# A change to a kernel

A Trainium2 kernel in raw Bass. Each change is traced through the code before it is run; then its result is given, and at the end why.

## The inputs

From the reference program:

~~~python
D_MODEL = 1024
BATCH = 1
SEQ = 256
DEPTH = 2
N_A = DEPTH // 2
N_B = DEPTH - N_A
M_HEADS = 4
M_DQK = 128
M_DV = D_MODEL // M_HEADS
M_CHUNK = 64
M_SPLITS = [M_HEADS * M_DQK, 2 * M_HEADS * M_DQK, 2 * M_HEADS * M_DQK + M_HEADS * M_DV,
            2 * M_HEADS * M_DQK + 2 * M_HEADS * M_DV, 2 * M_HEADS * M_DQK + 2 * M_HEADS * M_DV + M_HEADS]
M_IN = 2 * M_HEADS * M_DQK + 2 * M_HEADS * M_DV + 2 * M_HEADS
A_HEADS = 8
A_DH = D_MODEL // A_HEADS
ROT_DIM = A_DH // 4
ROPE_THETA = 500000.0
MOBA_BLOCK = 256
MOBA_TOPK = 3
Q_BLOCK = 128
D_FF = 2816
CONV_W = 3
EPS = 1e-6
D_CONV = 512
CONV_WIDTH = 31
N_HEADS = 8
D_HEAD_OUT = 64
D_ATTN = N_HEADS * D_HEAD_OUT
D_MIX = D_CONV + D_ATTN
Q_LORA = 256
KV_LORA = 128
N_IDX_HEADS = 8
D_IDX = 64
TOPK_MAX = 256
N_BUCKETS = 32
MAX_DISTANCE = 128
SPLIT_SIZES = (D_CONV, D_CONV, D_CONV, Q_LORA, KV_LORA, D_IDX, N_IDX_HEADS, D_ATTN)
D_IN_PROJ = sum(SPLIT_SIZES)
_drawn_inputs = setup_inputs
def setup_inputs(seed=0):
    out = dict(first_inputs(seed))
    for name, value in second_inputs(seed + 1).items():
        if name != "x":
            out[name + "_2"] = value
    return out
def setup_inputs(seed=0):
    import zlib
    import numpy as np
    out = dict(_drawn_inputs(seed))
    spreads = {}
    factors = {'kv_norm': 3.752,
     'k_norm': 4.663,
     'b_norm': 5.331,
     'b_q_norm': 4.8,
     'f_conv_b': 2.697,
     'conv_b_2': 3.037,
     'conv_ln_b_2': 4.277,
     'conv_ln_g_2': 2.87,
     'q_norm_g_2': 3.891,
     'kv_norm_g_2': 4.371,
     'g_post_2': 2.717}
    for name, (base, spread) in spreads.items():
        noise = np.random.default_rng([zlib.crc32(name.encode()), seed]).standard_normal(out[name].shape)
        drawn = base * np.exp(spread * noise) if base else spread * noise
        out[name] = __import__('jax').numpy.asarray(drawn.astype(out[name].dtype))
    for name, factor in factors.items():
        out[name] = (out[name] * factor).astype(out[name].dtype)
    return out
~~~

## The kernel

This version passes the check below. Parts that the changes do not touch are left out, as marked.

~~~python
from contextlib import ExitStack
import numpy as np
import concourse.bass as bass
from concourse import mybir
F32 = mybir.dt.float32
ALU = mybir.AluOpType
ACT = mybir.ActivationFunctionType
AX = mybir.AxisListType
P = 128
T = 256
TB = T // P
D = 1024
DC = D // P
EPS = 1e-6
# ... lines 15 to 20 left out
DEPTH = 2
# ... lines 22 to 42 left out
NCOL = -(-_n // P) * P
# ... lines 44 to 92 left out
def model(nc, I, out):
    with ExitStack() as ctx:
# ... lines 95 to 97 left out
        def S(name):
            if name not in sems:
                sems[name] = ctx.enter_context(nc.semaphore(name))
            return sems[name]
# ... lines 102 to 104 left out
        hT = sb("hT", [P, DC, T])
# ... lines 106 to 108 left out
        cols = sb("cols", [P, NCOL])
# ... lines 110 to 115 left out
        sml = sb("sml", [P, 192])
        mod = sb("mod", [P, DEPTH, 24])
        cact = sb("cact", [P, 8])
        pb = [ctx.enter_context(nc.psum_tensor(f"bank{i}", [P, 512], F32)) for i in range(8)]
        def W(a, b):
            return work[:, a:b]
        def pc(name, w, at=0):
# ... lines 123 to 128 left out
        ident = pc("ident", P)
# ... lines 130 to 132 left out
        m_v = three(W(2048, 4096), TB)
        m_o = three(W(4096, 6144), DC)
        m_num = three(W(6144, 8192), DC)
        m_gw = W(8192, 8704).rearrange("p (k n) -> p k n", k=DC)
        m_e = [W(8704 + 384 * i, 9088 + 384 * i) for i in range(2)]
        m_pt = [W(9472 + 384 * i, 9856 + 384 * i) for i in range(2)]
        m_y = xg
# ... lines 140 to 145 stand in the diff
        a_norm_cols = sml[:, 181:189]
        a_xq = three(W(0, 2048), DC)
        a_qT = three(W(0, 2048), 8)
        a_kt, a_qt = three(W(2048, 4096), TB), three(W(4096, 6144), TB)
        a_v = three(W(6144, 8192), TB)
# ... lines 151 to 153 left out
        a_rot = [W(10240 + 256 * i, 10496 + 256 * i).rearrange("p (b h d) -> p b h d", b=TB, h=8)
# ... lines 155 to 172 left out
        y_rows = x_rows
# ... lines 174 to 191 left out
        b_kvt = three(W(1792, 2048), TB)
# ... lines 193 to 198 left out
        b_sg = three(W(9348, 9860), 2)
        b_oT = three(W(10240, 12288), 8)
# ... lines 201 to 206 stand in the diff
        diag = three(ms[:, 0:T], TB)
        def cut(w, c, n=256):
# ... lines 209 to 219 left out
        def slot(n):
            return ring[:, place(n), :]
# ... lines 222 to 225 left out
        x_s = ring[:, 3, :].rearrange("p (k n) -> p k n", k=DC)
        t_x = [sq[:, 2 * i:2 * i + 2, :].rearrange("p a b -> p (a b)").rearrange("p (k n) -> p k n", k=4)
# ... lines 228 to 233 stand in the diff
        loads += [[(slot8(n), cut(I["b_w_q"][0], 256 * (n - 20)))] for n in range(20, 24)]
        loads += [[(slot8(n), cut(I["w_kv"], D + 256 * (n - 24)))] for n in range(24, 28)]
        loads += [[(slot8(n), cut(I["b_w_o"][0], 256 * (n - 28)))] for n in range(28, 32)]
        O_VAL, O_GATE, O_GC, O_CQ, O_KV, O_GA = 0, 512, 1024, 1536, 1792, 1992
        for l in range(DEPTH):
# ... lines 239 to 255 left out
        ring_count, before = [], []
# ... lines 257 to 263 left out
        def product(eng, n):
            eng.wait_ge(S("product"), n + 1)
        MIX_BANK = ((6, 7), (4, 5))
        X, CQ, KV, MEAN, VAR, OUT = range(6)
        def sums(l, i):
            return 4 + 4 * l + (0, 1, None, 2, 3)[i] + 1
        def sums_on_pe(l, i):
            return 4 + 5 * l + i + 1
# ... lines 272 to 278 stand in the diff
            def load(n):
                if before[n] is not None:
                    product(sp, before[n])
                for dst, src in loads[n]:
                    sp.dma_start(dst, src).then_inc(S(f"ring{place(n)}"), 16)
            def load_up(f, i, par, first=False):
                up = I["f_w_up"][f].rearrange("(k p) n -> p k n", p=P)
                if not first:
                    sp.wait_ge(S("up_done"), FF_STEPS * f + i - 1)
                for j, c in enumerate((i * 256, D_FF + i * 256)):
                    sp.dma_start(fring[:, par, j, :].rearrange("p (k n) -> p k n", k=8),
                                 up[:, :, bass.ds(c, 256)]).then_inc(S(f"f_up{par}"), 16)
            def load_down(f, i, par, first=False):
                down = I["f_w_down"][f].rearrange("(k p) n -> p k n", p=P)
                if not first:
                    sp.wait_ge(S("down_done"), FF_STEPS * f + i - 1)
                sp.dma_start(fring[:, par, 2, :].rearrange("p (k n) -> p k n", k=2),
                             down[:, bass.ds(2 * i, 2), :]).then_inc(S(f"f_down{par}"), 16)
            def load_ada(l, k):
                src = I["w_ada_2"][l].rearrange("(k p) n -> p k n", p=P)
                for half in range(2):
                    sp.wait_ge(S("ada_free"), 2 * (8 * l + k) + half + 1)
                    sp.dma_start(f_ada[:, half, :].unsqueeze(1),
                                 src[:, bass.ds(k, 1), 1536 * half:1536 * half + 1536])\
                        .then_inc(S(f"ada{half}"), 16)
            def ffn_loads(f):
                sp.wait_ge(S("up_done"), FF_STEPS * f + 1)
# ... lines 306 to 312 left out
            sp.wait_ge(S("x_in"), 32)
            for n in range(RING):
                if n == 2:
                    sp.wait_ge(S("param_in"), 16 * len(PIECES))
# ... lines 317 to 322 left out
            sp.wait_ge(S("rows_out"), 16)
            row = 3 * P + 1
            sp.dma_start(bass.AP(skewed, 0, [[row, P], [P * row, 8], [1, 3 * P]]),
                         bass.AP(scratch, 0, [[0, P], [3 * P, 8], [1, 3 * P]])).then_inc(S("bias_skewed"), 16)
            ffn_loads(0)
            sp.wait_ge(S("up_done"), FF_STEPS)
# ... lines 329 to 336 left out
            sp.wait_ge(S("up_done"), 2 * FF_STEPS)
            for n in range(36, 40):
                load(n)
            sp.wait_ge(S("bias_skewed"), 16)
            for dst, at, wide in ((biasT[:, :, 0:P], 2 * P - 1, P), (biasT[:, :, P:DIAG], P - 1, T)):
                sp.dma_start(dst, bass.AP(skewed, at, [[3 * P, P], [P * row, 8], [1, wide]])).then_inc(S("bias_in"), 16)
            sp.wait_ge(S("down_done"), 2 * FF_STEPS)
            for l in range(DEPTH):
                if l > 0:
                    sp.wait_ge(S("uv_done"), 3 * l)
                sp.dma_start(w_qidx, I["w_qidx_2"][l].rearrange("(k p) n -> p k n", p=P))\
                    .then_inc(S("small_in"), 16)
# ... lines 349 to 359 stand in the diff
            nc.gpsimd.memset(ones[:, :], 1.0).then_inc(S("ones_set"), 1)
            nc.gpsimd.memset(sml[:, 180:181], EPS).then_inc(S("ones_set"), 1)
# ... lines 362 to 364 left out
        def _(act):
            done = [0]
            def link(ins):
                done[0] = done[0] + 1
                ins.then_inc(S("act_step"), 1)
# ... lines 370 to 375 left out
            def guess(nn, tmp, dst):
                if nn >= 1:
                    act.wait_ge(S("rstd_done"), nn)
                nc.scalar.activation(dst, tmp, ACT.Exp, scale=-0.5).then_inc(S("guess_done"), 1)
            roots_of_ms = [0]
            def root_of_ms(nn, src, tmp, dst):
                roots_of_ms[0] += 1
                act.wait_ge(S("ms_done"), roots_of_ms[0])
                if nn >= 1:
                    act.wait_ge(S("rstd_done"), nn)
                after(link(nc.scalar.activation(tmp, src, ACT.Ln)))
                guess(nn, tmp, dst)
            def root(nn, sums_done, logs_done, bank, size, at=0):
                act.wait_ge(S("ss_done"), sums_done)
                if nn >= 1:
                    act.wait_ge(S("rstd_done"), nn)
# ... lines 392 to 395 left out
            def squares(k):
                tables(LN_EXP)
                for m in range(4):
                    act.wait_ge(S("h_ready"), 4 * k + m + 1)
                    nc.scalar.activation(sq[:, 2 * m:2 * m + 2, :], hT[:, 2 * m:2 * m + 2, :],
                                         ACT.Square).then_inc(S("sq_done"), 1)
            act.dma_start(ident, I["consts"][:, 0:P]).then_inc(S("ident_in"), 16)
# ... lines 403 to 434 left out
            nc.scalar.activation(cols[:, 0:512], pb[4][:, :], ACT.Copy).then_inc(S("cols_done"), 1)
# ... lines 436 to 448 left out
            for s in range(4):
# ... lines 450 to 452 left out
                for b in range(TB):
                    nc.scalar.activation(m_v[:, b, 256 * s:256 * s + 256], pb[(6 + s) % 8][:, 256 * b:256 * b + 256],
                                         ACT.Copy, scale=rcol[:, b:b + 1]).then_inc(S("m_v_out"), 1)
# ... lines 456 to 467 left out
            def numer(h):
                act.wait_ge(S("m_num_done"), h + 1)
                bank = pb[h % 2][:, :].rearrange("p (a b) -> p a b", a=2)
                nc.scalar.activation(m_num[:, 2 * h:2 * h + 2, :], bank, ACT.Copy).then_inc(S("m_num_out"), 1)
# ... lines 472 to 486 left out
            def ffn(f):
                def step(g, i, par, plain=False):
                    if not plain:
                        for c in range(2):
                            act.wait_ge(S("up_three"), 2 * (g - 1 - f) + c + 1)
                            nc.scalar.activation(f_p1[c], pb[4 + 2 * c][:, 0:P], ACT.Copy).then_inc(S("p1_out"), 1)
# ... lines 493 to 520 left out
            def rows_out(s):
                product(act, 16 + s)
                dst = (a_kt, a_qt, a_v)[s // 4]
                for b in range(TB):
                    c = 256 * (s % 4)
                    nc.scalar.activation(dst[:, b, c:c + 256], pb[banks[s]][:, 256 * b:256 * b + 256],
                                         ACT.Copy, scale=rcol[:, b:b + 1]).then_inc(S("tok_out"), 1)
# ... lines 528 to 546 left out
            for i, dst in ((0, a_kT), (1, a_qT)):
                for m in range(4):
                    act.wait_ge(S("a_turned"), 4 * i + m + 1)
                    nc.scalar.activation(dst[:, 2 * m:2 * m + 2, :],
                                         three(pb[(5, 6, 7, 0, 1, 2, 3, 4)[4 * i + m]][:, :], 2),
                                         ACT.Copy, scale=sml[:, 128 + i:129 + i]).then_inc(S("turn_out"), 1)
# ... lines 553 to 583 left out
            def attend(l):
                tables(LN_EXP)
                for n in range(10):
                    if 1 <= n < 9:
                        h = 8 * (1 + l) + n - 1
                        act.wait_ge(S("recip_done"), 8 * l + n)
                        for b, (x, y) in enumerate(((0, P), (P, DIAG))):
                            at = 144 + 2 * ((n - 1) % 2) + b
                            ins = nc.scalar.activation(p_sb[(n - 1) % 2][:, x:y], p_sb[(n - 1) % 2][:, x:y], ACT.Copy,
                                                       scale=sml[:, at:at + 1])
                        ins.then_inc(S("p_ready"), 1)
# ... lines 595 to 618 left out
            def layer(l):
                tables(LN_EXP)
                for m in range(4):
                    act.wait_ge(S("h_ready"), 4 * (4 + l) + m + 1)
                    nc.scalar.activation(xr[:, 2 * m + 1, 0:T], hT[:, 2 * m + 1, :], ACT.Copy,
                                         scale=gains[l][0][:, 2 * m + 1:2 * m + 2]).then_inc(S("xr_odd"), 1)
                    nc.scalar.activation(sq[:, 2 * m:2 * m + 2, :], hT[:, 2 * m:2 * m + 2, :],
                                         ACT.Square).then_inc(S("sq_done"), 1)
                root(root_no(l, X), sums_on_pe(l, X), logs(l, X), pb[7][:, 0:T], D)
                def shift(k):
                    act.wait_ge(S("xn_done"), 8 * l + k + 1)
                    nc.scalar.activation(xg[:, k, :], xg[:, k, :], ACT.Identity, bias=mod[:, l, k:k + 1])\
                        .then_inc(S("xs_done"), 1)
                def tap0(c):
                    act.wait_ge(S("glu_done"), 4 * l + c + 1)
                    if l > 0:
                        act.wait_ge(S("yn_done"), l)
# ... lines 636 to 641 stand in the diff
                    nc.scalar.activation(b_sg[:, c, :], b_gv[:, 2 * c, 0:T], ACT.Sigmoid,
                                         bias=b_gv[:, 2 * c, T:T + 1]).then_inc(S("glu_gate"), 1)
                    if c == 0:
                        shift(0)
                        shift(1)
                    tap0(c)
# ... lines 648 to 653 stand in the diff
                nc.scalar.activation(sq[:, 0:2, :], bank, ACT.Square).then_inc(S("cq_out"), 1)
                nc.scalar.activation(b_cq, bank, ACT.Copy).then_inc(S("cq_out"), 1)
                root(root_no(l, CQ), sums_on_pe(l, CQ), logs(l, CQ), pb[6][:, 0:T], 256)
                product(act, 35 + 16 * l)
                nc.scalar.activation(sq[:, 2, :], pb[5][:, 0:T], ACT.Square).then_inc(S("cq_out"), 1)
                nc.scalar.activation(b_kv, pb[5][:, 0:T], ACT.Copy).then_inc(S("cq_out"), 1)
                nc.scalar.activation(b_kidx[0:64, :], pb[5][0:64, T:2 * T], ACT.Copy).then_inc(S("cq_out"), 1)
                nc.scalar.activation(widx_row[64:72, :], pb[5][64:72, T:2 * T], ACT.Copy)\
# ... lines 662 to 664 left out
                root(root_no(l, KV), sums_on_pe(l, KV), logs(l, KV), pb[6][:, 0:T], 128, at=T)
# ... lines 666 to 679 left out
                nc.scalar.activation(b_kvt, three(pb[5][:, 0:T], 2), ACT.Copy).then_inc(S("kvt_out"), 1)
# ... lines 681 to 691 left out
                for m in range(2):
                    product(act, 39 + 16 * l + m)
# ... lines 694 to 698 left out
                root(root_no(l, VAR), sums_on_pe(l, VAR), logs(l, VAR), pb[3][:, 0:T], D_CONV)
# ... lines 700 to 702 left out
                    nc.scalar.activation(b_z[:, c, :], b_z[:, c, :], ACT.Silu,
                                         bias=col("conv_ln_b_2", 4 * l + c)).then_inc(S("zs_done"), 1)
# ... lines 705 to 712 stand in the diff
                            product(act, 45 + 16 * l + 2 * j)
                        bank = pb[MIX_BANK[j][b]][:, :]
# ... lines 715 to 730 stand in the diff
            def feat(n, bank, x, w=None, nk=DC, chunks=2, at=0, x_ready=None, last_of_slot=True):
                w = slot8(n) if w is None else w
                arrived(pe, n)
                for c in range(chunks):
                    for k in range(nk):
                        if c == 0 and x_ready is not None:
                            x_ready(k)
                        last = mm(bank[:, T * c:T * (c + 1)], w[:, k, at + P * c:at + P * (c + 1)], x[:, k, :],
                                  start=(k == 0), stop=(k == nk - 1))
                return last.then_inc(S("product"), 1) if last_of_slot else last
            def token(n, bank, x, x_ready=None):
# ... lines 742 to 748 left out
                last.then_inc(S("product"), 1)
            def ss(n, bank, src=None):
                pe.wait_ge(S("sum_done"), n)
                mm(bank, ones[:, 0:P], sq[:, 0, :] if src is None else src, start=True, stop=True).then_inc(S("ss_done"), 1)
# ... lines 753 to 767 left out
            nc.tensor.transpose(pb[7][:, 0:8], a_norm_rows, ident[0:8, 0:8]).then_inc(S("a_norm_turned"), 1)
# ... lines 769 to 788 left out
            pe.wait_ge(S("rstd_done"), 1)
# ... lines 790 to 856 left out
            pe.wait_ge(S("rstd_done"), 2)
# ... lines 858 to 980 left out
            pe.wait_ge(S("rstd_done"), 4)
# ... lines 982 to 1005 left out
            def values(n):
                if n < 8:
                    i, b, half = n // 4, n // 2 % 2, n % 2
# ... lines 1009 to 1017 left out
                    if n % 4 == 3:
                        last.then_inc(S("product"), 1)
# ... lines 1020 to 1026 left out
                    pe.wait_ge(S("o_out"), 8)
                feat(28 + m, pb[m], a_oT)
            ffn(1, 3)
# ... lines 1030 to 1035 stand in the diff
                    for c in range(2):
                        if i == 1:
                            pe.wait_ge(S("glu_done"), 4 * l + c + 1)
                        for k in range(DC):
                            if i == 0 and c == 0:
# ... lines 1041 to 1052 stand in the diff
                            last = mm(pb[1 + 2 * c][:, 0:wide], slot8(load + 1)[:, k, P * c:P * (c + 1)], x[:, k, :],
                                      start=(k == 0), stop=(k == DC - 1))
                        last.then_inc(S("gate_half" if c == 0 else "product"), 1)
                def kv_sum():
                    pe.wait_ge(S("cq_out"), 6 * l + 6)
                    pe.wait_ge(S("cqn_done"), l + 1)
                    mm(pb[6][:, 0:T], ones[:, 0:P], sq[:, 2, :], start=True, stop=True).then_inc(S("ss_done"), 1)
                    for b in range(TB):
                        last = nc.tensor.transpose(pb[4][:, 8 * b:8 * b + 8], widx_row[64:72, P * b:P * (b + 1)],
                                                   ident[64:72, 64:72])
                    last.then_inc(S("wcol_turned"), 1)
# ... lines 1064 to 1069 stand in the diff
                    for k in range(DC):
# ... lines 1071 to 1076 stand in the diff
                arrived(pe, n + 6)
                pe.wait_ge(S("small_in"), 32 * (l + 1))
                w_uq = slot(n + 6).rearrange("p (k n) -> p k n", k=2)
# ... lines 1080 to 1086 left out
                for b in range(TB):
                    last = nc.tensor.transpose(pb[5][:, P * b:P * (b + 1)], b_kvn[:, P * b:P * (b + 1)], ident)
# ... lines 1089 to 1115 left out
                def conv_gates(i):
                    m, c, half = i // 4, i // 2 % 2, i % 2
# ... lines 1118 to 1126 left out
                    if i % 4 == 3:
                        last.then_inc(S("product"), 1)
                def mix(j, b, k0, k1):
                    bank = pb[MIX_BANK[j][b]]
                    for m in range(2):
                        load = n + 12 + 2 * j + m
                        if k0 == 4 and b == 0:
                            arrived(pe, load)
                        for k in range(k0, k1):
                            last = mm(bank[:, T * m:T * (m + 1)], y2[:, k, P * b:P * (b + 1)],
                                      slot8(load)[:, k, :], start=(m == 0 and k == 4),
                                      stop=(k == 3), skip_group_check=True)
                        if k0 <= 2 and k1 == 4 and b == 1:
                            last.then_inc(S("product"), 1)
                    if k1 == 4 and b == 0:
                        last.then_inc(S("mix_done"), 1)
# ... lines 1143 to 1195 left out
                mix(1, 1, 4, 7)
                pe.wait_ge(S("y2_attn"), 3 * l + 3)
                mix(0, 0, 7, 8)
                mix(0, 1, 7, 8)
                mix(1, 0, 7, 8)
                mix(1, 1, 7, 8)
                w_pw2 = slot(n + 11).rearrange("p (k n) -> p k n", k=CC)
                feat(n + 11, pb[0], b_z, w=w_pw2, nk=CC, at=0, last_of_slot=False,
                     x_ready=lambda k: pe.wait_ge(S("zs_done"), CC * l + k + 1)).then_inc(S("pw2_first"), 1)
                feat(n + 11, pb[1], b_z, w=w_pw2, nk=CC, at=256)
                pe.wait_ge(S("y2_conv"), 2 * l + 1)
# ... lines 1207 to 1236 stand in the diff
            done = [0, 0]
            def link(ins):
                ins.then_inc(S("dve_step"), 1)
# ... lines 1240 to 1243 left out
            def then(ins):
                after(link(ins))
            def mean_square(logs_done, bank, dst, size):
                dve.wait_ge(S("ln_done"), logs_done)
                then(v.tensor_scalar(dst, bank, -0.5 / size, -0.5 * EPS, ALU.mult, ALU.add))
            def newton(nn, a, y, t, by=None):
                dve.wait_ge(S("guess_done"), nn + 1)
                then(v.tensor_tensor(t, y, a, ALU.mult))
                then(v.tensor_tensor(t, t, y, ALU.mult))
                if by is not None:
                    then(v.tensor_tensor(y, y, by, ALU.mult))
                v.scalar_tensor_tensor(y, t, 1.5, y, ALU.add, ALU.mult).then_inc(S("rstd_done"), 1)
                dve.wait_ge(S("rstd_done"), nn + 1)
            def fold(x, n, last):
# ... lines 1258 to 1260 left out
                v.tensor_tensor(x[:, 0, :], x[:, 0, :], x[:, 1, :], ALU.add).then_inc(S(last), 1)
            def gained(k, dst, name, sem, at=0, pairs=range(4)):
                for c in range(2 * pairs[0], 2 * pairs[-1] + 2):
                    if c % 2 == 0:
                        dve.wait_ge(S("h_ready"), 4 * k + c // 2 + 1)
                    v.tensor_scalar(dst[:, c, :], hT[:, c, :], col(name, at + c), None, ALU.mult)\
                        .then_inc(S(sem), 1)
            def fold_pairs(sem, base):
# ... lines 1269 to 1271 left out
                v.tensor_tensor(sq[:, 0, :], sq[:, 0, :], sq[:, 1, :], ALU.add).then_inc(S("sum_done"), 1)
# ... lines 1273 to 1283 left out
            def add_pair(m, bank):
                x = hT[:, 2 * m:2 * m + 2, :]
                v.tensor_tensor(x, x, three(bank[:, :], 2), ALU.add).then_inc(S("h_ready"), 1)
            for m in range(4):
                dve.wait_ge(S("x_turned"), m + 1)
                v.tensor_copy(hT[:, 2 * m:2 * m + 2, :], three(pb[m][:, :], 2)).then_inc(S("h_ready"), 1)
# ... lines 1290 to 1327 left out
            def m_decay(h):
# ... lines 1329 to 1334 left out
                v.tensor_tensor(e[:, T:DIAG], src[:, P:T], pc("mask_st", P), ALU.add).then_inc(S("m_tmp"), 1)
# ... lines 1336 to 1341 left out
            for h in range(M_HEADS):
# ... lines 1343 to 1354 left out
                v.tensor_tensor(x[:, 0, :], x[:, 0, :], x[:, 1, :], ALU.add).then_inc(S("m_sqs"), 1)
# ... lines 1356 to 1364 left out
            v.tensor_scalar(rows[0:4, 5, :], r0, 1.0 / M_DV, EPS, ALU.mult, ALU.add).then_inc(S("ms_done"), 1)
            a, y, t = rows[0:4, 5, :], rows[0:4, 7, :], rows[0:4, 2, :]
            dve.wait_ge(S("ms_done"), 1)
            dve.wait_ge(S("guess_done"), 2)
# ... lines 1369 to 1371 left out
            for h in range(M_HEADS):
# ... lines 1373 to 1379 left out
                for i in range(2):
                    c = 2 * h + i
                    ins = v.scalar_tensor_tensor(m_y[:, c, :], m_num[:, c, :], col("a_h_norm", c), m_o[:, c, :],
                                                 ALU.mult, ALU.mult)
                ins.then_inc(S("m_y_done"), 1)
# ... lines 1385 to 1390 left out
            def modulation(l, m0, m1):
# ... lines 1392 to 1400 left out
                then(v.tensor_tensor(mod[:, l, :], mod[:, l, :], cols[:, a:a + 24], ALU.add))
            def raw(l, m):
                dve.wait_ge(S("h_ready"), 4 * (4 + l) + m + 1)
                v.tensor_scalar(xr[:, 2 * m, 0:T], hT[:, 2 * m, :], gains[l][0][:, 2 * m:2 * m + 1], None, ALU.mult)\
                    .then_inc(S("xr_even"), 1)
            def layer_gains(l):
                gp, gq = gains[l]
# ... lines 1408 to 1414 stand in the diff
                mean_square(nth + 1, pb[0][:, 0:T], ms[:, 0:T], D)
                newton(nn, ms[:, 0:T], rbc, nwt[:, 0:T])
                for c in range(DC):
                    ins = v.scalar_tensor_tensor(x_s[:, c, :], hT[:, c, :], col("f_norm", DC * f + c), rbc,
                                                 ALU.mult, ALU.mult)
                ins.then_inc(S("x_s_ready"), 1)
# ... lines 1421 to 1427 left out
                def plain_out(g):
                    dve.wait_ge(S("up_done"), g + 1)
                    for q in range(2):
                        ins = v.tensor_tensor(f_u[:, q, :, 2:2 + T], three(pb[6 + q][:, :], 2), rbc2, ALU.mult)
                    ins.then_inc(S("u_ready"), 1)
                def products_out(g):
                    for c in range(2):
# ... lines 1435 to 1448 left out
                        ins = v.tensor_tensor(f_u[:, 1, c, 2 + P:2 + T], f_u43[c][:, 1, :], two[:, 0:P], ALU.add)
                    ins.then_inc(S("u_ready"), 1)
                def step(g, i, par, ada=None, plain=False, turn=None):
# ... lines 1452 to 1458 left out
                    for tap in (1, 2):
                        marks = [] if tap == 1 else marks
                        new = []
                        for q in (1, 0):
                            for c in range(2):
# ... lines 1464 to 1468 left out
                                ins = v.scalar_tensor_tensor(f_t[q][:, c, :], f_u[:, q, c, tap:tap + T],
                                                             col(f"f_conv_w{f}", 44 * tap + n), f_t[q][:, c, :],
                                                             ALU.mult, ALU.add)
                                if tap == 2 and q == 1 and c == 1:
                                    ins.then_inc(S("gate_conv"), 1)
# ... lines 1474 to 1477 left out
                    if ada is not None:
                        for half in range(2):
                            dve.wait_ge(S(f"ada{half}"), ada + 16 * 8 * f)
                            acc = f_acc[:, 1536 * half:1536 * half + 1536]
                            k = cact[:, bass.ds(i - 2, 1)]
                            ins = v.scalar_tensor_tensor(acc, f_ada[:, half, :], k, acc, ALU.mult, ALU.add)
                            ins.then_inc(S("ada_free"), 1)
                            dve.wait_ge(S("ada_free"), ada_turn(g, half))
# ... lines 1486 to 1535 left out
            for i, x in ((0, a_kt), (1, a_qt)):
# ... lines 1537 to 1540 left out
                v.tensor_scalar(sml[:, 0:16], sml[:, 0:16], 1.0 / A_DH, EPS, ALU.mult, ALU.add)\
                    .then_inc(S("ms_done"), 1)
                dve.wait_ge(S("ms_done"), 2 + i)
                dve.wait_ge(S("guess_done"), nn + 1)
# ... lines 1545 to 1563 left out
            def attention(a, scale, added, between=None):
                for n in range(9):
                    if n < 8:
# ... lines 1567 to 1571 left out
                        for b, (lo, hi) in enumerate(((0, P), (P, DIAG))):
                            ins = v.tensor_tensor_reduce(x[:, lo:hi], pb[n % 2][:, lo:hi], extra[:, lo:hi],
# ... lines 1574 to 1595 left out
            def layer(l):
                n = 32 + 16 * l
                gp, gq = gains[l]
# ... lines 1599 to 1601 left out
                def normed(k0, k1):
                    for k in range(k0, k1):
                        v.scalar_tensor_tensor(xg[:, k, :], hT[:, k, :], gp[:, k:k + 1], rbc, ALU.mult, ALU.mult)\
                            .then_inc(S("xn_done"), 1)
# ... lines 1606 to 1645 left out
                v.tensor_tensor(sq[:, 1, :], sq[:, 1, :], sq[:, 0, :], ALU.add).then_inc(S("sum_done"), 1)
# ... lines 1647 to 1650 left out
                for c in range(2):
                    ins = v.scalar_tensor_tensor(b_cqn[:, c, :], b_cq[:, c, :], col("q_norm_g_2", 2 * l + c), rbc,
                                                 ALU.mult, ALU.mult)
                ins.then_inc(S("cqn_done"), 1)
# ... lines 1655 to 1670 left out
                for r, heads in enumerate(IDX_ORDER):
# ... lines 1672 to 1675 left out
                    for i, h in enumerate(heads):
# ... lines 1677 to 1683 left out
                        ins = v.scalar_tensor_tensor(acc, relu[r % 2][:, wide * i:wide * (i + 1)],
# ... lines 1685 to 1687 left out
                        else:
                            ins.then_inc(S("relu_read"), 1)
# ... lines 1690 to 1698 left out
                def masked_bias(m):
                    if l == 0 and m == 0:
                        dve.wait_ge(S("bias_in"), 32)
                    v.tensor_tensor(am[:, 2 * m:2 * m + 2, :], biasT[:, 2 * m:2 * m + 2, :],
                                    kmask.unsqueeze(1).broadcast_to([P, 2, DIAG]), ALU.add).then_inc(S("am_done"), 1)
# ... lines 1704 to 1710 left out
                for n_head in range(9):
# ... lines 1712 to 1715 left out
                    if n_head < 8:
# ... lines 1717 to 1722 left out
                        for b, (lo, hi) in enumerate(((0, P), (P, DIAG))):
                            ins = v.tensor_tensor_reduce(x[:, lo:hi], pb[n_head % 2][:, lo:hi], am[:, n_head, lo:hi],
                                                         -KV_LORA ** -0.5, 3.4e38, ALU.add, ALU.min,
                                                         sml[:, at + b:at + b + 1])
                        ins.then_inc(S("max_done"), 1)
# ... lines 1728 to 1751 left out
                newton(root_no(l, VAR), ms[:, 0:T], rbc, nwt[:, 0:T])
# ... lines 1753 to 1756 left out
                for m in range(2):
                    if m == 0:
                        dve.wait_ge(S("pw2_first"), l + 1)
                    else:
# ... lines 1761 to 1788 stand in the diff
INPUTS = ["x", "a_norm", "a_w_in", "a_b_gates", "a_h_norm", "a_w_out", "kv_norm", "w_kv", "k_norm", "b_norm",
          "b_w_q", "b_q_norm", "b_w_o", "f_norm", "f_w_up", "f_conv_w", "f_conv_b", "f_w_down", "c_2",
# ... lines 1791 to 1808 left out
~~~

## The check

Each version is built for the chip and then run in the instruction-level simulator with its race detector on. The run must end, and the outputs must be finite and agree with the reference within bounds. A version can fail by a data race, a semaphore race, a deadlock, NaN or inf, wrong values, a read of memory that it has not written, or a refusal by the build. The simulator fills memory that was never written with NaN and refuses most reads of bytes that still belong to an earlier tile.

## Change 1, to the kernel above

~~~diff
--- before.py
+++ after.py
@@ -140,6 +140,7 @@
         m_sqn = sq[:, 0:4, :]
         rows = W(9856, 11904)[0:36, :].rearrange("p (a t) -> p a t", a=8)
         scratch = nc.dram_tensor("bias_rows", (8, 3 * P), F32)
+        gain_row = nc.dram_tensor("gain_row", (1, D), F32)
         skewed = nc.dram_tensor("bias_skewed", (8, P * (3 * P + 1)), F32)
         pstage = three(W(0, NCOL), NTURN)
         a_norm_rows = W(11776, 11904)[0:8, :]
@@ -201,6 +202,7 @@
         b_ysq = three(W(0, 1024), CC)
         xr = W(9864, 9864 + DC * (T + 1)).rearrange("p (k t) -> p k t", k=DC)
         b_gv = W(4096, 4096 + 4 * (T + 1)).rearrange("p (a t) -> p a t", a=4)
+        h_tok = hT[:, :, :].rearrange("p a b -> p (a b)").rearrange("p (b n) -> p b n", b=TB)
         rstd_one = rstd[:, 0:T + 1]
         gains = [(sml[:, 148:156], sml[:, 172:180]), (sml[:, 156:164], sml[:, 164:172])]
         b_ytok = W(2048, 4096).rearrange("p (b n) -> p b n", b=TB)
@@ -228,6 +230,7 @@
                for i in range(4)]
         def slot8(n):
             return slot(n).rearrange("p (k n) -> p k n", k=8)
+        gain_all = slot(56)[:, 0:D]
         loads = [[(slot8(n), cut(I["a_w_in"][0], 256 * n))] for n in range(12)]
         loads += [[(slot8(n), cut(I["a_w_out"][0], 256 * (n - 12)))] for n in range(12, 16)]
         loads += [[(slot8(n), cut(I["w_kv"], 256 * (n - 16)))] for n in range(16, 20)]
@@ -272,7 +275,7 @@
         def logs(l, i):
             return 4 + 4 * l + (0, 1, 2, None, 3)[i] + 1
         def root_no(l, i):
-            return 7 + 5 * l + (0, 1, 2, None, 3, 4)[i]
+            return 7 + 6 * l + (0, 1, 2, None, 3, 4)[i]
         block = ctx.enter_context(nc.Block())
         @block.sync
         def _(sp):
@@ -349,11 +352,17 @@
                 sp.dma_start(w_uv, I["w_uv_2"][l].rearrange("h p n -> p h n")).then_inc(S("small_in"), 16)
                 for n in (range(40, 48) if l == 0 else range(48, 64)):
                     load(n)
-            for half in range(2):
-                for b in range(TB):
-                    sp.wait_ge(S("y_cp"), 2 * half + b + 1)
-                    sp.dma_start(out[0, P * b:P * (b + 1), 512 * half:512 * half + 512],
-                                 y_rows[:, b, 512 * half:512 * half + 512]).then_inc(S("stored"), 16)
+            sp.wait_ge(S("gains_set"), 2)
+            sp.dma_start(bass.AP(gain_row, 0, [[1, P], [P, DC]]), gains[1][1],
+                         allow_slow_non_contiguous=True).then_inc(S("gain_row_out"), 16)
+            product(sp, 56)
+            sp.wait_ge(S("gain_row_out"), 16)
+            sp.dma_start(gain_all, bass.AP(gain_row, 0, [[0, P], [1, D]])).then_inc(S("gain_in"), 16)
+            for b in range(TB):
+                for j in range(2):
+                    sp.wait_ge(S("out_ready"), 2 * b + j + 1)
+                    sp.dma_start(out[0, P * b:P * (b + 1), 512 * j:512 * j + 512],
+                                 h_tok[:, b, 512 * j:512 * j + 512]).then_inc(S("stored"), 16)
             sp.wait_ge(S("stored"), 64)
         @block.gpsimd
         def _(pool):
@@ -636,6 +645,12 @@
                     nc.scalar.activation(b_y[:, c, :], b_a[:, c, 0:T], ACT.Identity,
                                          bias=col("conv_b_2", 4 * l + c),
                                          scale=col("conv_w_2", 124 * l + c)).then_inc(S("conv0_done"), 1)
+                def tokens_out(b):
+                    act.wait_ge(S("xn_done"), 8 * DEPTH)
+                    for half in range(2):
+                        act.wait_ge(S("h_turned"), 4)
+                        nc.scalar.activation(h_tok[:, b, 512 * half:512 * half + 512], pb[4 + 2 * b + half][:, :], ACT.Copy)\
+                            .then_inc(S("tokens_cp"), 1)
                 tables(SIGMOID)
                 for c in range(2):
                     act.wait_ge(S("gate_scaled"), 2 * l + c + 1)
@@ -648,6 +663,8 @@
                     if c == 0:
                         for k in range(2, DC):
                             shift(k)
+                    if l == 1:
+                        tokens_out(c)
                 tables(LN_EXP)
                 product(act, 34 + 16 * l)
                 bank = three(pb[4][:, :], 2)
@@ -705,8 +722,8 @@
                 act.wait_ge(S("gates_cp"), 2 * l + 2)
                 nc.scalar.activation(y2[:, 0:4, :], y2[:, 0:4, :], ACT.Silu).then_inc(S("conv_gate"), 1)
                 tables(LN_EXP)
-                for j in range(2):
-                    for b in range(TB):
+                for b in range(TB):
+                    for j in range(2):
                         if b == 0:
                             act.wait_ge(S("mix_done"), 2 * l + j + 1)
                         else:
@@ -715,16 +732,12 @@
                         nc.scalar.activation(sq[:, 4 * j + 2 * b:4 * j + 2 * b + 2, :].rearrange("p a b -> p (a b)"), bank,
                                              ACT.Square, accum_out=sml[:, 2 * j + b:2 * j + b + 1])\
                             .then_inc(S("out_sq"), 1)
-                        nc.scalar.activation(b_ytok[:, b, 512 * j:512 * j + 512], bank, ACT.Copy)\
-                            .then_inc(S("out_cp"), 1)
-                root_of_ms(root_no(l, OUT), sml[:, 4:6], sml[:, 6:8], sml[:, 8:10])
+                        if l == 0:
+                            nc.scalar.activation(b_ytok[:, b, 512 * j:512 * j + 512], bank, ACT.Copy)\
+                                .then_inc(S("out_cp"), 1)
+                    root_of_ms(root_no(l, OUT) + b, sml[:, 4 + b:5 + b], sml[:, 6 + b:7 + b], sml[:, 8 + b:9 + b])
             for l in range(DEPTH):
                 layer(l)
-            for half in range(2):
-                for b in range(TB):
-                    act.wait_ge(S("h_turned"), 2 * half + b + 1)
-                    nc.scalar.activation(y_rows[:, b, 512 * half:512 * half + 512], pb[4 + 2 * b + half][:, :],
-                                         ACT.Copy).then_inc(S("y_cp"), 1)
         @block.tensor
         def _(pe):
             mm = nc.tensor.matmul
@@ -1030,6 +1043,11 @@
             pe.wait_ge(S("mod_red"), 10)
             def layer(l):
                 n = 32 + 16 * l
+                def turn_tokens(b, half, chunks):
+                    for c in chunks:
+                        last = nc.tensor.transpose(pb[4 + 2 * b + half][:, P * (c % 4):P * (c % 4) + P],
+                                                   hT[:, c, P * b:P * (b + 1)], ident)
+                    return last
                 def glu(load, i, between):
                     x, wide = (xr, T + 1) if i == 0 else (xg, T)
                     arrived(pe, load)
@@ -1041,12 +1059,20 @@
                                 pe.wait_ge(S("xr_odd" if k % 2 else "xr_even"), 4 * l + k // 2 + 1)
                             last = mm(pb[2 * c][:, 0:wide], slot8(load)[:, k, P * c:P * (c + 1)], x[:, k, :],
                                       start=(k == 0), stop=(k == DC - 1))
+                            if l == 1 and i == 0 and c == 0 and k % 2 == 1:
+                                turned = turn_tokens(0, k // 4, (k - 1, k))
+                                if k in (3, 7):
+                                    turned.then_inc(S("h_turned"), 1)
                         if c == 0:
                             arrived(pe, load + 1)
                             if i == 1:
                                 between()
                         else:
                             last.then_inc(S("product"), 1)
+                            if l == 1 and i == 0:
+                                turn_tokens(1, 0, range(4)).then_inc(S("h_turned"), 1)
+                                pe.wait_ge(S("rstd_done"), root_no(l, X) + 1)
+                                turn_tokens(1, 1, range(4, 8)).then_inc(S("h_turned"), 1)
                         for k in range(DC):
                             if i == 0 and c == 0 and k == 4:
                                 between()
@@ -1064,6 +1090,8 @@
                 glu(n, 0, lambda: ss(sums(l, X), pb[7][:, 0:T]))
                 if l == 0:
                     pe.wait_ge(S("mod_red"), 12)
+                if l == 1:
+                    pe.wait_ge(S("tokens_cp"), 2)
                 feat(n + 2, pb[4], xg, x_ready=lambda k: pe.wait_ge(S("xs_done"), 8 * l + k + 1))
                 arrived(pe, n + 3)
                 for at, wide in ((0, P), (P, 72)):
@@ -1071,6 +1099,8 @@
                         last = mm(pb[5][0:wide, 2 * at:2 * at + T], slot8(n + 3)[:, k, at:at + wide], xg[:, k, :],
                                   start=(k == 0), stop=(k == DC - 1))
                     if at == 0:
+                        if l == 1:
+                            pe.wait_ge(S("tokens_cp"), 4)
                         ss(sums(l, CQ), pb[6][:, 0:T], sq[:, 1, :])
                 last.then_inc(S("product"), 1)
                 glu(n + 4, 1, kv_sum)
@@ -1207,30 +1237,26 @@
                 mix(0, 0, 0, 2)
                 pe.wait_ge(S("y2_conv"), 2 * l + 2)
                 mix(0, 0, 2, 4)
+                mix(1, 0, 0, 4)
                 mix(0, 1, 0, 4)
-                for b in range(TB):
-                    mix(1, b, 0, 4)
-                for m in range(4):
-                    for c in range(2):
-                        for b in range(TB):
-                            if m == 0 and c == 0:
-                                pe.wait_ge(S("diag_done"), 2 * l + b + 1)
-                            if m == 2 and c == 0 and b == 0:
-                                pe.wait_ge(S("out_cp"), 4 * l + 4)
+                mix(1, 1, 0, 2)
+                def turn_back(b):
+                    pe.wait_ge(S("out_cp"), 2 * b + 2)
+                    pe.wait_ge(S("diag_done"), b + 1)
+                    for m in range(4):
+                        for c in range(2):
                             at = 256 * m + P * c
-                            last = mm(pb[m][:, T * c + P * b:T * c + P * (b + 1)], b_ytok[:, b, at:at + P],
+                            last = mm(pb[m][:, T * c + P * b:T * c + P * b + P], b_ytok[:, b, at:at + P],
                                       diag[:, b, :], start=True, stop=True)
-                    last.then_inc(S("y_turned"), 1)
+                        if b == 1:
+                            last.then_inc(S("y_turned"), 1)
+                if l == 0:
+                    turn_back(0)
+                mix(1, 1, 2, 4)
+                if l == 0:
+                    turn_back(1)
             for l in range(DEPTH):
                 layer(l)
-            for half in range(2):
-                for b in range(TB):
-                    for c in range(4):
-                        if b == 0 and c % 2 == 0:
-                            pe.wait_ge(S("h_ready"), 24 + 2 * half + c // 2 + 1)
-                        last = nc.tensor.transpose(pb[4 + 2 * b + half][:, P * c:P * (c + 1)],
-                                                   hT[:, 4 * half + c, P * b:P * (b + 1)], ident)
-                    last.then_inc(S("h_turned"), 1)
         @block.vector
         def _(dve):
             v = nc.vector
@@ -1408,7 +1434,8 @@
                 a = COLS["g_pre_2"][0] + 8 * l
                 then(v.scalar_tensor_tensor(gp, mod[:, l, 8:16], 1.0, cols[:, a:a + 8], ALU.add, ALU.mult))
                 a = COLS["g_post_2"][0] + 8 * l
-                then(v.tensor_tensor(gq, mod[:, l, 16:24], cols[:, a:a + 8], ALU.mult))
+                v.tensor_tensor(gq, mod[:, l, 16:24], cols[:, a:a + 8], ALU.mult).then_inc(S("gains_set"), 1)
+                dve.wait_ge(S("gains_set"), l + 1)
             def ffn(f, nth, nn):
                 residual_norm(nth)
                 g0 = FF_STEPS * f
@@ -1761,28 +1788,44 @@
                         product(dve, n + 11)
                     x = y2[:, 2 * m:2 * m + 2, :]
                     v.tensor_tensor(x, x, three(pb[m][:, :], 2), ALU.mult).then_inc(S("y2_conv"), 1)
-                dve.wait_ge(S("out_sq"), 4 * l + 4)
-                a, y = sml[:, 4:6], sml[:, 8:10]
-                then(v.tensor_tensor(a, sml[:, 0:2], sml[:, 2:4], ALU.add))
-                v.tensor_scalar(a, a, 1.0 / D, EPS, ALU.mult, ALU.add).then_inc(S("ms_done"), 1)
-                dve.wait_ge(S("ms_done"), 4 + l)
-                dve.wait_ge(S("guess_done"), root_no(l, OUT) + 1)
-                then(v.tensor_scalar(a, a, -0.5, None, ALU.mult))
-                newton(root_no(l, OUT), a, y, sml[:, 10:12])
                 if l + 1 < DEPTH:
                     v.memset(rstd[:, T:T + 1], 1.0)
                     v.tensor_copy(xr[:, :, T:T + 1], mod[:, l + 1, 0:DC].unsqueeze(2))
+                def gained_out(b, j):
+                    dve.wait_ge(S("out_sq"), 4 * l + 2 * b + j + 1)
+                    v.tensor_tensor(b_ytok[:, b, 512 * j:512 * j + 512], pb[MIX_BANK[j][b]][:, :],
+                                    gain_all[:, 512 * j:512 * j + 512], ALU.mult).then_inc(S("gained_out"), 1)
                 for b in range(TB):
-                    v.tensor_scalar(diag[:, b, :], ident, y[:, b:b + 1], None, ALU.mult)\
-                        .then_inc(S("diag_done"), 1)
-                for m in range(4):
-                    dve.wait_ge(S("y_turned"), 4 * l + m + 1)
-                    for c in range(2):
-                        x = hT[:, 2 * m + c, :]
-                        ins = v.scalar_tensor_tensor(x, pb[m][:, T * c:T * (c + 1)],
-                                                     gq[:, 2 * m + c:2 * m + c + 1], x, ALU.mult, ALU.add)
-                    ins.then_inc(S("h_ready"), 1)
-                    if l + 1 < DEPTH:
+                    if l == 1:
+                        dve.wait_ge(S("gain_in"), 16)
+                        gained_out(b, 0)
+                    dve.wait_ge(S("out_sq"), 4 * l + 2 * b + 2)
+                    a, y = sml[:, 4 + b:5 + b], sml[:, 8 + b:9 + b]
+                    then(v.tensor_tensor(a, sml[:, b:b + 1], sml[:, 2 + b:3 + b], ALU.add))
+                    v.tensor_scalar(a, a, 1.0 / D, EPS, ALU.mult, ALU.add).then_inc(S("ms_done"), 1)
+                    if l == 1:
+                        gained_out(b, 1)
+                    dve.wait_ge(S("ms_done"), 4 + 2 * l + b)
+                    dve.wait_ge(S("guess_done"), root_no(l, OUT) + b + 1)
+                    then(v.tensor_scalar(a, a, -0.5, None, ALU.mult))
+                    newton(root_no(l, OUT) + b, a, y, sml[:, 10 + b:11 + b])
+                    if l == 0:
+                        v.tensor_scalar(diag[:, b, :], ident, y, None, ALU.mult).then_inc(S("diag_done"), 1)
+                    else:
+                        dve.wait_ge(S("gained_out"), 2 * b + 2)
+                        dve.wait_ge(S("tokens_cp"), 4)
+                        for j in range(2):
+                            x = h_tok[:, b, 512 * j:512 * j + 512]
+                            v.scalar_tensor_tensor(x, b_ytok[:, b, 512 * j:512 * j + 512], y, x, ALU.mult, ALU.add)\
+                                .then_inc(S("out_ready"), 1)
+                if l == 0:
+                    for m in range(4):
+                        dve.wait_ge(S("y_turned"), m + 1)
+                        for c in range(2):
+                            x = hT[:, 2 * m + c, :]
+                            ins = v.scalar_tensor_tensor(x, pb[m][:, T * c:T * (c + 1)],
+                                                         gq[:, 2 * m + c:2 * m + c + 1], x, ALU.mult, ALU.add)
+                        ins.then_inc(S("h_ready"), 1)
                         raw(l + 1, m)
             for l in range(DEPTH):
                 layer(l)
~~~

### Trace

1. Hunks in order.
   - New DRAM `gain_row`. `h_tok` is a second view of `hT`. `gain_all` is the first 1024 columns of `slot(56)`. `root_no` strides by 6.
   - SP drops the `y_cp` stores, sends `gains[1][1]` through `gain_row` into `gain_all`, and stores from `h_tok` on `out_ready`.
   - ACT gains `tokens_out`; the output loop becomes b-outer, with `out_cp` only for l=0 and one root per b. The tail copies go.
   - PE gains `turn_tokens` (banks 4 to 7) inside layer 1's first `glu`, two `tokens_cp` waits, reordered `mix`, and `turn_back` for l=0. The tail transposes go.
   - DVE: `gains_set`, moved memset and xr column copy, per-b roots, `gained_out`, and the final update on `h_tok`.

2. Root numbering. Layer 0: X=7, CQ=8, KV=9, VAR=10, OUT=11 and 12. Layer 1: X=13 through OUT=17 and 18. Each root adds one to `guess_done` and one to `rstd_done`, so numbers stay consecutive. `ms_done` was 3 before the layers; DVE waits `4 + 2 * l + b` = 4, 5, 6, 7, and ACT's `roots_of_ms` reaches the same four values. ACT at b=1, l=0 waits `rstd_done` 12, the b=0 Newton result. Consistent.

3. Mix order and counts. `product` is incremented inside the m loop when `k0 <= 2 and k1 == 4 and b == 1`. `mix(0,1,0,4)` gives two, `mix(1,1,0,2)` gives none, `mix(1,1,2,4)` gives two. ACT's `product(act, 45 + 16*l + 2*j)` needs 46 then 48 in layer 0: met in that order. `mix_done` comes from `mix(0,0,2,4)` then `mix(1,0,0,4)`, so j=0 then j=1 as awaited. Splitting `mix(1,1)` leaves bank 5's group open across `turn_back(0)`, which writes only banks 0 to 3, so no `first_mm` clears bank 5 (the Trainium skill's PSUM page makes the cleared region the bank).

4. Can `turn_back(0)` deadlock? PE waits `out_cp` 2 and `diag_done` 1. ACT's b=0 iterations need `mix_done` 1 and 2, both issued earlier on PE. DVE's b=0 path needs `out_sq` 2 and the ACT root placed straight after b=0. None needs `mix(1,1,2,4)`. Then `turn_back(1)` needs `out_cp` 4 and `diag_done` 2, which need the finished `mix(1,1)`, already issued. `y_turned` rises four times, only at b=1, after both halves of each bank are written; DVE reads `pb[m]` at `m + 1`. No cycle.

5. Are banks 0 to 3 free at `turn_back(0)`? Banks 0 and 1 were read by DVE into `y2_conv`, awaited at `2 * l + 2`. Older ACT and DVE reads of 2 and 3 precede `out_cp` and `diag_done` on those queues. The `diag` bytes (`ms`) are rewritten in layer 1 only after DVE passes `y_turned` 4.

6. `turn_tokens` in layer 1. Targets: b=0 gives banks 4, 5; b=1 gives 6, 7. These are exactly the layer 0 mix banks, whose ACT readers are covered by PE's earlier `out_cp` 4 wait. Bank 7 also receives the X sum at c=0, k=4; its ACT and DVE readers finish before `rstd_done` 14, and PE waits `root_no(1, X) + 1` = 14 before writing bank 7 again. That Newton needs `ss_done`, issued in c=0, so the wait can be met.
   Source readiness: at odd k both `xr_even` and `xr_odd` for the pair were awaited. DVE's `raw` follows its own hT update and ACT's copy waited `h_ready`, so both chunks are final.

7. Does ACT overwrite `hT` too early? `tokens_out(0)` waits `xn_done` 16 and `h_turned` 4. `h_turned` increments at k=3, k=7, after `(1,0)` and after `(1,1)`: four, covering every transpose read. `xn_done` 16 covers DVE's normed reads, and `raw` precedes them on DVE. The Square reads feed the sum that led to `rstd_done` 14. All printed hT readers are ordered before the overwrite.

8. Deadlock around `tokens_cp`. PE waits for 2 before writing bank 4 in `feat(n + 2)`. ACT reaches `tokens_out(0)` after `tap0(0)` and shifts 2 to 7, which need PE's c=0 gate and DVE's normed tiles. PE issues the remaining c=1 gate before its wait. `tokens_cp` 4 needs ACT's c=1 Sigmoid and `tap0(1)`, fed by `glu(n,0)`. PE's wait for 4 stands just before the CQ sum into bank 6; bank 5 was freed by `tokens_cp` 2. The DVE lines producing `gate_scaled` and `glu_done` are left out; ACT already did that work before its CQ squares, so nothing printed makes a cycle.

9. Gains through DRAM. Store pattern `[[1, P], [P, DC]]` puts (p, c) at p + 128c, the feature index. The load broadcasts all 1024 to every partition. SP waits `gains_set` 2 before, and `gain_row_out` 16 between; the DMA page's rule that a dependent DMA must wait on the completion count is kept. The call site of `layer_gains` is left out; `gains_set, l + 1` assumes layer 0 first.
   Slot 56: `product(sp, 56)` waits 57. ACT's `product(act, 39 + 16 * l + m)` identifies 56 as the m=1 product of layer 1, and matmuls complete in order, so its weights are consumed. Whether loads 57 to 63 share `place(56)` depends on `place`, which is left out.

10. Final DVE path. `gained_out(b, j)` waits `out_sq` 4+2b+j+1, after ACT's Square of the same bank, and layer 1 has no later ACT copy, so no bank conflict. One PSUM and one SBUF input is legal. `b_ytok` is read after `gained_out` 2b+2, y after `rstd_done`, h_tok after `tokens_cp` 4. `out_ready` counts 1 to 4 match the SP's `2 * b + j + 1`. Values: (raw × gain) × rstd + h, the old formula in token layout.

11. The moved `v.tensor_copy(xr[:, :, T:T + 1], ...)`. It formerly ran after `out_sq` 4, so after all mixes; now it runs after `y2_conv`. Column T of chunk k lies at 9864+257k+256 = 10120, 10377 up to 11919, inside `b_oT` (10240 to 12288). PE's reads of `b_oT` produce attention values gated by `y2_attn` 3l+3, before pw2; DVE waited `product(n + 11)`, after that. Mix still reads `y2`, whose definition is left out; nothing printed puts it there.

12. Removed waits: `y_cp`, the tail `h_turned` and the last `h_ready` waits go together with their increments. `stored` still reaches 64 from four DMAs.

13. Weighing: no fault follows from the printed lines. The riskiest access is ACT's write of `h_tok` over live `hT`, closed by `act.wait_ge(S("h_turned"), 4)` together with `xn_done` 16. Residual risk lies in unseen `place`, `y2` placement and left-out waits. The forecast is a pass.

Verdict before the run: it passes the check (chance of passing: 77 in 100).

### Result

The version passed the check. It also gave the right result on a Trainium2 chip.

## Why change 1 passed

A near version failed with a data race:

~~~text
RaceCondition: Single-core race (core 0)
WRITE(hT) without proper synchronization with prior op READ(hT) which is PE instruction #2673, but this WRITE is only synchronized with PE instructions through #2664.
Prior Instruction I-3801 :  PE Matmult out=[dt.float32@bank6_set:[[512, 128], [1, 128]]] in=[dt.float32@consts_set:[[2256, 128], [1, 128]], dt.float32@hT_set+128:[[2048, 128], [1, 128]]] start_tensor_calc=True stop_tensor_calc=True is_transpose=True tile_size=(128, 128) tile_position=(0, 0) 
[cut]
~~~

From that version to this one:

~~~diff
--- before.py
+++ after.py
@@ -649,5 +649,5 @@
                     act.wait_ge(S("xn_done"), 8 * DEPTH)
                     for half in range(2):
-                        act.wait_ge(S("h_turned"), 2 * b + half + 1)
+                        act.wait_ge(S("h_turned"), 4)
                         nc.scalar.activation(h_tok[:, b, 512 * half:512 * half + 512], pb[4 + 2 * b + half][:, :], ACT.Copy)\
                             .then_inc(S("tokens_cp"), 1)
@@ -1792,18 +1792,18 @@
                     v.memset(rstd[:, T:T + 1], 1.0)
                     v.tensor_copy(xr[:, :, T:T + 1], mod[:, l + 1, 0:DC].unsqueeze(2))
+                def gained_out(b, j):
+                    dve.wait_ge(S("out_sq"), 4 * l + 2 * b + j + 1)
+                    v.tensor_tensor(b_ytok[:, b, 512 * j:512 * j + 512], pb[MIX_BANK[j][b]][:, :],
+                                    gain_all[:, 512 * j:512 * j + 512], ALU.mult).then_inc(S("gained_out"), 1)
                 for b in range(TB):
                     if l == 1:
                         dve.wait_ge(S("gain_in"), 16)
-                        for j in range(2):
-                            if b == 0:
-                                dve.wait_ge(S("mix_done"), 2 * l + j + 1)
-                            else:
-                                product(dve, n + 13 + 2 * j)
-                            v.tensor_tensor(b_ytok[:, b, 512 * j:512 * j + 512], pb[MIX_BANK[j][b]][:, :],
-                                            gain_all[:, 512 * j:512 * j + 512], ALU.mult).then_inc(S("gained_out"), 1)
+                        gained_out(b, 0)
                     dve.wait_ge(S("out_sq"), 4 * l + 2 * b + 2)
                     a, y = sml[:, 4 + b:5 + b], sml[:, 8 + b:9 + b]
                     then(v.tensor_tensor(a, sml[:, b:b + 1], sml[:, 2 + b:3 + b], ALU.add))
                     v.tensor_scalar(a, a, 1.0 / D, EPS, ALU.mult, ALU.add).then_inc(S("ms_done"), 1)
+                    if l == 1:
+                        gained_out(b, 1)
                     dve.wait_ge(S("ms_done"), 4 + 2 * l + b)
                     dve.wait_ge(S("guess_done"), root_no(l, OUT) + b + 1)
~~~

The place most easily broken is ACT's write through `h_tok`, which is a token-major view of the same bytes as `hT`. `h_tok[:, 0, 0:512]` is flat columns 0 to 511, that is `hT` chunks 0 and 1 for all 256 tokens. So a b=0 copy destroys tokens 128 to 255, which the b=1 transposes still have to read.

`act.wait_ge(S("h_turned"), 4)` keeps it right. PE raises `h_turned` after (0,0), (0,1), (1,0) and (1,1), so 4 means every transpose has read `hT`.

The near version waited `2 * b + half + 1`, which is 1 for the first copy: its own bank is ready, but not the bytes it overwrites. The message names the unprotected reader: a transpose into bank6 from `hT_set+128`, which is chunk 0, tokens 128 to 255, in `turn_tokens(1, 0)`. The cut message does not name the writer; it is likely the b=0, half=0 copy, the only `tokens_out` write that covers chunk 0.

The wait for 4 makes no cycle on the printed lines: PE's path to it needs `rstd_done` 14 and layer 1's first `glu` matmuls, none of which needs `tokens_cp`.

The deciding rule, that a write through an alias must follow every read of the bytes, comes from the code and the message.

The trace in hindsight. Step 7 decided it, naming the wait for 4 as covering all four transpose groups, without spelling out that a b=0 copy spans b=1's tokens. Step 11 is false in one place: it puts "10120, 10377 up to 11919, inside" `b_oT`, but 10120 lies below 10240; only k=1 to 7 fall inside, and nothing hangs on it. Steps 5, 8, 9 and 11 rested partly on left-out lines: older readers of banks 2 and 3, the makers of `glu_done`, `place`, and `y2` with `b_oT`'s reads. The simulator pass settles these for its run, and the separate chip run gave the right result.

To carry over. When a copy writes a re-laid-out view over the tensor it came from, map each write's flat range back to the old layout and make it wait for every reader of those bytes, not only for the producer of its own input.
